# A change to a kernel

A Trainium2 kernel in raw Bass. Each change is traced through the code before it is run; then its result is given, and at the end why.

## The inputs

From the reference program:

~~~python
D_MODEL = 1024
BATCH = 1
SEQ = 1024
DEPTH = 1
DEC_BATCH = 8
DEC_SEQ = 1
PAST_LEN = 1024
PAGE_SIZE = 128
HEAD_DIM = 64
NSA_HEADS = 8
CMP_BLOCK = 32
SEL_BLOCK = 64
TOP_N = 16
WINDOW = 512
DIFF_HEADS = 4
DIFF_KV_HEADS = 2
DIFF_GROUP = DIFF_HEADS // DIFF_KV_HEADS
DIFF_VDIM = 2 * HEAD_DIM
NSA_WIDTH = NSA_HEADS * HEAD_DIM
DIFF_WIDTH = DIFF_HEADS * DIFF_VDIM
D_FF = ((8 * D_MODEL + 3 * 256 - 1) // (3 * 256)) * 256
Q_BLOCK = 128
CACHE_SIZES = (HEAD_DIM, HEAD_DIM, HEAD_DIM, HEAD_DIM, DIFF_KV_HEADS * 2 * HEAD_DIM, DIFF_KV_HEADS * DIFF_VDIM)
CACHE_W = sum(CACHE_SIZES)
WIN_W = 2 * HEAD_DIM
IN_SIZES = (NSA_WIDTH, CACHE_W, WIN_W, 3 * NSA_HEADS, DIFF_HEADS * 2 * HEAD_DIM, 2 * D_MODEL)
IN_W = sum(IN_SIZES)
FORCE_SCORE = 1e9
NEG_INF = -1e30
EPS = 1e-6
kernel_name = 'nsa_diffattn_gated_merge_step'
~~~

The reference program's inputs, by name, type and shape:

~~~text
x_prompt: float32 [1, 1024, 1024]
x_sample: float32 [8, 1, 1024]
cache_kv: float32 [1, 80, 128, 768]
state_win_kv: float32 [1, 8, 512, 128]
page_table: int32 [8, 8]
c_prompt: float32 [1, 1024]
c_sample: float32 [8, 1024]
w_ada: float32 [1, 1024, 6144]
b_ada: float32 [1, 6144]
norm1_g: float32 [1, 1024]
norm2_g: float32 [1, 1024]
w_in: float32 [1, 1024, 3992]
nsa_q_norm: float32 [1, 64]
nsa_k_norm: float32 [1, 3, 64]
nsa_cmp_wk: float32 [1, 32]
nsa_cmp_wv: float32 [1, 32]
nsa_cmp_pe: float32 [1, 32, 64]
diff_q_norm: float32 [1, 64]
diff_k_norm: float32 [1, 64]
diff_lambda: float32 [1, 4, 64]
diff_subln: float32 [1, 128]
w_br_nsa: float32 [1, 512, 1024]
w_br_diff: float32 [1, 512, 1024]
w_out: float32 [1, 1024, 1024]
w_ffn_in: float32 [1, 1024, 5632]
w_ffn_out: float32 [1, 2816, 1024]
~~~

## The kernel

This version passes the check below. Parts that the changes do not touch are left out, as marked.

~~~python
from contextlib import ExitStack
import numpy as np
import concourse.bass as bass
from concourse import mybir
F32 = mybir.dt.float32
F32R = mybir.dt.float32r
I32 = mybir.dt.int32
ALU = mybir.AluOpType
ACT = mybir.ActivationFunctionType
AX = mybir.AxisListType
ds = bass.ds
P = 128
D = 1024
KD = D // P
SEQ = 1024
TT = SEQ // P
NDEC = 8
NTOK = SEQ + NDEC
NC9 = NDEC + 1
HD = 64
NH = 8
NDH = 4
WINDOW = 512
PAST = 1024
PAGE = 128
NPAGE = PAST // PAGE
# ... lines 27 to 30 left out
C_QN, C_CK, C_CV, C_SK, C_SV, C_DK, C_DV, C_WK, C_WV, C_G, C_QD, C_M = np.cumsum(
# ... lines 32 to 37 left out
TCH = NTOK // 3
assert ZCH * NZCH == ZW and TCH * 3 == NTOK
MODC = 512
NMOD = 6 * D // MODC
class Scope:
# ... lines 43 to 55 left out
    def sb(self, name, shape, dt=F32, side=None):
        return self.stack.enter_context(self.nc.sbuf_tensor(f"{self.tag}_{name}", shape, dt, side=side or self.side))
    def ps(self, name, shape, dt=F32):
        return self.stack.enter_context(self.nc.psum_tensor(f"{self.tag}_{name}", shape, dt))
    def sem(self, name):
        self.sems.append(self.nc.alloc_semaphore(f"{self.tag}_{name}"))
        return self.sems[-1]
    def pool_sem(self, name):
        return self.nc.alloc_semaphore(f"{self.tag}_{name}")
def f32(ap):
    return ap.bitcast(F32)
def modulation_and_h(nc, io, g):
    ZC = 486
    NZ = ZW // ZC
    with Scope(nc, "mod") as s:
# ... lines 71 to 97 left out
        FIRST = 6
        units = lambda n: range(max(0, 3 * (n - FIRST)), max(0, min(2 * KD, 3 * (n - FIRST) + 3)))
        with nc.Block() as block:
# ... lines 101 to 124 left out
            def _(act):
# ... lines 126 to 137 left out
                for n in range(2 * KD):
# ... lines 139 to 143 left out
                    act.activation(hf[n % 2][:], pt[n % 3][:], ACT.Identity, bias=g.modT[:, k, NDEC:NC9],
                                   scale=aT[:, k, NDEC:NC9]).then_inc(h_sb, 1)
            @block.tensor
            def _(pe):
# ... lines 148 to 154 left out
                def mod_transposed(n):
# ... lines 156 to 158 left out
                    for q in range(4):
                        at = n * MODC + q * P
                        mm = pe.transpose(pq[:, q * NC9:(q + 1) * NC9], mod[:, at:at + P], g.ident[0:NC9, 0:NC9])
                    mm.then_inc(modT_ps, 1)
                for n in range(NMOD):
# ... lines 164 to 176 left out
                    for u in units(n):
                        k, half = u // 2, u % 2
# ... lines 179 to 195 left out
            def _(dve):
# ... lines 197 to 205 left out
                for n in range(NMOD):
# ... lines 207 to 224 left out
                    for u in units(n):
                        k, half = u // 2, u % 2
# ... lines 227 to 248 left out
def project_token_major(nc, io, g, a):
    NM6 = ZW // ZCH
    ORDER = Z_ORDER
    g.tsel = a.sb("tsel", [P, SEQ])
    g.twin = a.sb("twin", [P, WINDOW + P])
    g.tcmp = a.sb("tcmp", [P, TT * 32])
# ... lines 255 to 257 left out
    with Scope(nc, "z") as s:
# ... lines 259 to 270 left out
        units = [(n, t) for n in range(NM6) for t in range(TT)]
        turns = {u: i for i, u in enumerate((n, t) for n, t in units if n in closing)}
        with nc.Block() as block:
# ... lines 274 to 285 left out
            def _(pool):
                n = 0
                def table(out, width, pattern, base):
# ... lines 289 to 384 left out
            def _(pe):
                for u, (n, t) in enumerate(units):
# ... lines 387 to 392 left out
                    for k in range(KD):
                        for q, (x, b) in enumerate(((g.hT_hi, whi), (g.hT_lo, whi), (g.hT_hi, wlo))):
# ... lines 395 to 397 left out
NORMS = [(C_QN, NH, 0), (C_SK, 1, 8), (C_DK, 4, 9), (C_WK, 1, 13), (C_QD, 8, 14)]
NG = 22
KEYS = [(C_SK, 8, 1), (C_WK, 13, 2)] + [(C_DK + HD * i, 9 + i, 3) for i in range(4)]
def attention_tiles(g, s):
    g.oss = s.sb("oss", [P, TT, NDH])
    g.G = s.sb("G", [P, TT, 24])
    g.rows_out = s.sem("rows_out")
def prepare_keys(nc, io, g, a):
    g.kkd = a.sb("kkd", [P, 4 * SEQ], F32R)
    g.kk = [a.sb(f"kk{i}", [P, SEQ], F32R) for i in range(2)]
    g.kk += [g.kkd[:, i * SEQ:(i + 1) * SEQ] for i in range(4)]
    g.kkc = a.sb("kkc", [P, 32], F32R)
    g.vcb = a.sb("vcb", [P, 4, HD])
    with Scope(nc, "keys") as s:
# ... lines 412 to 419 left out
        pk = [s.ps(f"pk{i}", [P, SEQ]) for i in range(2)]
        pcmp = s.ps("pcmp", [32, 2, HD])
        pkc = s.ps("pkc", [P, 32])
        qs, kn, kd, kt, khi, klo, cp, cs, gat = (s.sem(n) for n in ("qs", "kn", "kd", "kt", "khi", "klo", "cp", "cs", "gat"))
        with nc.Block() as block:
            @block.scalar
            def _(act):
                act.wait_ge(cs, 3)
                act.activation(kcsq[:], kc[:], ACT.Square, accum_out=kcs[:]).then_inc(gat, 1)
                act.wait_ge(cs, 4)
                act.activation(kcs[:], kcs[:], ACT.Sqrt).then_inc(gat, 1)
                for i in range(6):
                    act.wait_ge(kt, i + 1)
                    act.activation(g.kk[i][:], pk[i % 2][:], ACT.Copy).then_inc(khi, 1)
            @block.tensor
            def _(pe):
                pe.wait_ge(cp, 1)
                for v in range(2):
# ... lines 438 to 441 left out
                    mm.then_inc(cs, 1)
                for i in range(6):
# ... lines 444 to 446 left out
                    for t in range(TT):
                        mm = pe.transpose(pk[i % 2][:, t * P:(t + 1) * P], kdup[i % 2][:, t].rearrange("p a b -> p (a b)"), g.ident[:])
                    mm.then_inc(kt, 1)
                pe.wait_ge(kd, 7)
                pe.transpose(pkc[:], kcd[:].rearrange("p a b -> p (a b)"), g.ident[0:32, 0:32]).then_inc(kt, 1)
            def low(dve, i):
                dve.wait_ge(khi, i + 1)
                dve.tensor_tensor(g.kk[i][HD:P, :], pk[i % 2][HD:P, :], f32(g.kk[i][HD:P, :]), ALU.subtract).then_inc(klo, 1)
            @block.vector
            def _(dve):
                dve.tensor_tensor(ckp[:], g.z[:, 0:TT, C_CK:C_CV], g.pe4[:].unsqueeze(1).broadcast_to([P, TT, HD]), ALU.add).then_inc(cp, 1)
                dve.memset(g.vcb[:], 0.0).then_inc(qs, 1)
                dve.wait_ge(qs, 1)
                dve.wait_ge(cs, 2)
                for h in range(4):
                    dve.tensor_copy(g.vcb[32 * h:32 * h + 32, h, :], pcmp[:, 1, :]).then_inc(qs, 1)
                dve.tensor_copy(kc[:], pcmp[:, 0, :]).then_inc(cs, 1)
                dve.wait_ge(gat, 1)
                dve.tensor_scalar(kcs[:], kcs[:], 1.0 / HD, EPS, ALU.mult, ALU.add).then_inc(cs, 1)
                for i, (c, slot, gain) in enumerate(KEYS):
                    if i >= 1:
                        dve.wait_ge(kd, i)
                    dve.tensor_tensor(knorm[:], g.z[:, 0:TT, c:c + HD],
                                      rs[:, 0:TT, slot:slot + 1].broadcast_to([P, TT, HD]), ALU.mult).then_inc(kn, 1)
                    dve.wait_ge(kn, i + 1)
                    if i >= 2:
                        dve.wait_ge(kt, i - 1)
                    gk = g.gain[:, gain + 1, :]
                    dve.tensor_tensor(kdup[i % 2][:], knorm[:].unsqueeze(2).broadcast_to([P, TT, 2, HD]),
                                      gk.unsqueeze(1).unsqueeze(1).broadcast_to([P, TT, 2, HD]), ALU.mult).then_inc(kd, 1)
                    if i >= 1:
                        low(dve, i - 1)
                low(dve, 5)
                dve.wait_ge(gat, 2)
                dve.reciprocal(kcs[:], kcs[:]).then_inc(cs, 1)
                dve.wait_ge(cs, 5)
                dve.tensor_scalar(kc[:], kc[:], kcs[:, 0:1], None, ALU.mult).then_inc(cs, 1)
                dve.wait_ge(cs, 6)
                dve.tensor_tensor(kcd[:], kc[:].unsqueeze(1).broadcast_to([32, 2, HD]),
                                  g.gain[0:32, 1:2, :].broadcast_to([32, 2, HD]), ALU.mult).then_inc(kd, 1)
                dve.wait_ge(kt, 7)
                dve.tensor_copy(g.kkc[:], pkc[:]).then_inc(cs, 1)
                dve.wait_ge(cs, 7)
                dve.tensor_tensor(g.kkc[HD:P, :], pkc[HD:P, :], f32(g.kkc[HD:P, :]), ALU.subtract).then_inc(cs, 1)
# ... lines 491 to 506 stand in the diff
        total = s.sb("total", [P, NU])
        share = s.sb("share", [P, 2, 2])
        scmp = s.sb("scmp", [P, TT, 32])
        cm = s.sb("cm", [P, TT])
        cs = s.sb("cs", [P, TT])
# ... lines 512 to 734 stand in the diff
    second = np.cumsum([0] + [n - 1 for n in groups]).tolist()
    NG2 = second[TT]
    NT = TT + NG2
    with Scope(nc, "dif") as s:
        qd = s.sb("qd", [P, TT, 2, 2, HD])
        qhi = [s.sb(f"qhi{m}", [P, SEQ], F32R) for m in range(2)]
        qlo = [s.sb(f"qlo{m}", [P, SEQ], F32R) for m in range(2)]
        prob = [s.sb(f"prob{i}", [P, SEQ]) for i in range(6)]
        probT = [s.sb(f"probT{i}", [P, TT, P]) for i in range(2)]
        nmax = s.sb("nmax", [P, NU])
        total = s.sb("total", [P, NU])
        share = s.sb("share", [P, TT, 2])
        factor = s.sb("factor", [P, 2])
        oss = g.oss
        junk = [s.sb(f"junk{i}", [P, P]) for i in range(2)]
        sc = [s.ps(f"sc{i}", [P, SEQ]) for i in range(2)]
        tp = [s.ps(f"tp{i}", [P, 512]) for i in range(2)]
        out = [s.ps(f"out{i}", [P, P]) for i in range(2)]
        q_dup, q_ps, q_hi, q_lo = s.sem("q_dup"), s.sem("q_ps"), s.sem("q_hi"), s.sem("q_lo")
        sc_full, sc_free = s.sem("sc_full"), s.sem("sc_free")
        tab, biased, p_full = s.sem("tab"), s.sem("biased"), s.sem("p_full")
        joined, shares = s.sem("joined"), s.sem("shares")
        tp_full, tp_act, tp_dve = s.sem("tp_full"), s.sem("tp_act"), s.sem("tp_dve")
        turn = s.sem("turn")
        pv_done, o_free, o_step = s.sem("pv_done"), s.sem("o_free"), s.sem("o_step")
        o_mean, o_root, o_inv, o_norm = s.sem("o_mean"), s.sem("o_root"), s.sem("o_inv"), s.sem("o_norm")
        def normalise_head(eng, j):
            o = g.z[:, :, C_QD + j * 2 * HD:C_QD + (j + 1) * 2 * HD]
            eng.wait_ge(o_inv, 1 if j < NDH - 1 else 2)
            eng.tensor_tensor(o, o, oss[:, :, j:j + 1].broadcast_to([P, TT, 2 * HD]), ALU.mult).then_inc(o_norm, 1)
            eng.wait_ge(o_norm, 2 * j + 1)
            eng.tensor_tensor(o, o, g.subln[:].unsqueeze(1).broadcast_to([P, TT, 2 * HD]), ALU.mult).then_inc(o_norm, 1)
        with nc.Block() as block:
            @block.gpsimd
            def _(pool):
                for j in range(NDH):
                    pool.wait_ge(q_ps, j * 2 + 1)
                    for m in range(2):
                        for d in range(2):
                            c = C_QD + (2 * j + m) * HD
                            pool.tensor_copy(qd[:, :, m, d, :], g.z[:, 0:TT, c:c + HD]).then_inc(q_dup, 1)
                pool.wait_ge(q_ps, NDH * 2 + 1)
                pool.sem_inc(q_dup, 4)
# ... lines 778 to 780 left out
            def _(pe):
                pe.sem_inc(pv_done, 2)
                pe.sem_inc(q_ps, 1)
                def transpose_queries(j):
                    pe.wait_ge(q_dup, j * 4 + 4)
                    for m in range(2):
                        pe.wait_ge(sc_free, j * (NU + 2) + m + 1)
                        for t in range(TT):
                            mm = pe.transpose(sc[m][:, t * P:(t + 1) * P], qd[:, t, m].rearrange("p a b -> p (a b)"), g.ident[:])
                        mm.then_inc(q_ps, 1)
                def transpose_probs(j, v):
                    nt = v + 1
                    pe.wait_ge(joined, j * TT + v + 1)
                    for gr in range(groups[v]):
                        if gr == 0:
                            pe.wait_ge(tp_act, j * TT + v + 1)
                        else:
                            pe.wait_ge(tp_dve, j * NG2 + second[v] + 1)
                        for q in range(4 * gr, min(nt, 4 * gr + 4)):
                            mm = pe.transpose(tp[gr][:, (q - 4 * gr) * P:(q - 4 * gr + 1) * P],
                                              prob[2 * (v % 3)][:, q * P:(q + 1) * P], g.ident[:])
                        mm.then_inc(tp_full, 1)
                def values(n, j, v):
                    nt = v + 1
                    pe.wait_ge(o_free, j * TT + v + 1)
                    for gr in range(groups[v]):
                        if gr == 0:
                            pe.wait_ge(tp_act, j * TT + v + 2)
                        else:
                            pe.wait_ge(tp_dve, j * NG2 + second[v] + 2)
                        for q in range(4 * gr, min(nt, 4 * gr + 4)):
                            mm = pe.matmul(out[v % 2][:], probT[v % 2][:, q, :],
                                           g.z[:, q, ds(n * 2 * HD + C_DV, 2 * HD)], start=(q == 0), stop=(q == nt - 1))
                    mm.then_inc(pv_done, 1)
                def scores(n, j, i):
                    for m in range(2):
                        pe.wait_ge(sc_free, j * (NU + 2) + 2 * i + m + 3)
                        for a, b in key_chunks((i + 1) * P):
                            for x, q in enumerate((qhi[m], qlo[m])):
                                mm = pe.matmul(sc[m][:, a:b], q[:, i * P:(i + 1) * P], g.kkd[:, ds(n * 2 * SEQ + m * SEQ + a, b - a)],
                                               start=(x == 0), stop=(x == 1))
                        mm.then_inc(sc_full, 1)
                transpose_queries(0)
                with pe.Fori(0, NDH // 2) as n:
                    for gg in range(2):
                        j = n * 2 + gg
                        for i in range(TT + 3):
# ... lines 828 to 833 left out
                            if i > 2:
                                values(n, j, i - 3)
            @block.scalar
            def _(act):
                act.sem_inc(tp_act, 1)
                act.sem_inc(o_free, 2)
                def finish(j, i):
                    act.wait_ge(pv_done, j * TT + i + 3)
                    act.activation(g.z[:, i, ds(j * 2 * HD + C_QD, 2 * HD)], out[i % 2][:], ACT.Copy, scale=share[:, i, 0:1]).then_inc(o_step, 1)
                    act.activation(junk[i % 2][:], out[i % 2][:], ACT.Square, scale=share[:, i, 0:1],
                                   accum_out=oss[:, i, ds(j, 1)]).then_inc(o_free, 1)
                def queries_hi(j):
                    for m in range(2):
                        act.wait_ge(q_ps, j * 2 + m + 2)
                        act.activation(qhi[m][:], sc[m][:], ACT.Copy).then_inc(q_hi, 1)
                queries_hi(0)
                for j in range(NDH):
                    for i in range(TT + 2):
                        if i > 1:
                            v = i - 2
                            n = min(4, v + 1)
                            act.wait_ge(tp_full, j * NT + v + second[v] + 1)
                            act.wait_ge(pv_done, j * TT + v + 1)
                            act.activation(probT[v % 2][:, 0:n, :].rearrange("p a b -> p (a b)"), tp[0][:, 0:n * P],
                                           ACT.Copy).then_inc(tp_act, 1)
                        if i < TT:
                            for m in range(2):
# ... lines 861 to 863 left out
                                act.activation(pr, pr, ACT.Exp, bias=nmax[:, u:u + 1], scale=-1.0,
                                               accum_out=total[:, u:u + 1]).then_inc(p_full, 1)
# ... lines 866 to 877 left out
            def _(dve):
# ... lines 879 to 884 left out
                def queries_lo(j):
                    for m in range(2):
                        dve.wait_ge(q_hi, j * 2 + m + 1)
                        dve.tensor_tensor(qlo[m][:], sc[m][:], f32(qhi[m][:]), ALU.subtract).then_inc(q_lo, 1)
                        dve.wait_ge(q_lo, j * 2 + m + 1)
                        dve.sem_inc(sc_free, 1)
# ... lines 891 to 943 left out
T_CMP, T_SN, T_S, T_FIRST, T_MAP, T_IDX, T_SUM, T_END = np.cumsum(
# ... lines 945 to 957 left out
def merge_branches(nc, io, g):
    KB = NH * HD // P
    with Scope(nc, "br") as s:
# ... lines 961 to 963 left out
        late = g.x2[:].rearrange("p t d -> p (t d)")
        gate = [late[:, i * 2 * NTOK:(i + 1) * 2 * NTOK].rearrange("p (b t) -> p b t", b=2) for i in range(2)]
# ... lines 966 to 970 left out
        NU = 4 * KB + 1
# ... lines 972 to 978 left out
        def oT(u):
            if u < NU - 1:
                half = slice(u % 2 * 512, u % 2 * 512 + 512)
# ... lines 982 to 1076 left out
def output_and_norm(nc, io, g):
    NU = TT + 1
    with Scope(nc, "out") as s:
# ... lines 1080 to 1109 left out
        with nc.Block() as block:
# ... lines 1111 to 1129 left out
            def _(act):
# ... lines 1131 to 1134 left out
                for t in order:
# ... lines 1136 to 1147 left out
                    elif t != "decode":
                        for k in range(KD):
# ... lines 1150 to 1154 left out
                            act.activation(hf[u % 2][:], pt[u % 3][:], ACT.Identity, bias=g.modT[:, 3 * KD + k, NDEC:NC9],
                                           scale=aT[:, k, NDEC:NC9]).then_inc(h_sb, 1)
            @block.tensor
            def _(pe):
                pe.wait_ge(w_lo, 2)
                n = 0
                for t in order:
# ... lines 1162 to 1180 left out
                    else:
                        half = int(t[-1])
# ... lines 1183 to 1250 left out
def feed_forward(nc, io, g):
    NF = D_FF // P
    NU = TT + 1
# ... lines 1254 to 1266 left out
        total = g.x2[:].rearrange("p t d -> p (t d)")[:, 0:KD * NTOK].rearrange("p (k t) -> p k t", k=KD)
# ... lines 1268 to 1427 left out
            def finish(dve):
                f = NF - 1
                dve.wait_ge(o_read, f * NO + NO + 4)
                late = total[:, :, SEQ:NTOK]
                dve.tensor_tensor(late, late, g.modT[:, 5 * KD:6 * KD, 0:NDEC], ALU.mult).then_inc(scaled_s, 1)
                bank = (pg, pv)
                for t in range(NU):
                    r = rows(t)
                    dve.wait_ge(xr_in[t], 16)
                    if t >= 2:
                        dve.wait_ge(y_out[t % 2], t // 2 * 16)
                    for c in range(2):
                        cs = slice(c * 512, (c + 1) * 512)
                        dve.wait_ge(y_ps, 2 * t + c + 1)
                        dve.tensor_tensor(y[t % 2][0:r, cs], bank[c][t % 2][0:r, :], xr[t % 4][0:r, cs], ALU.add).then_inc(y_ready, 1)
# ... lines 1443 to 1476 left out
def gates_and_decode(nc, io, g):
    NM = MC // P
    NP = NDEC // 2
    R = 16
    NW = WINDOW // P
    NY = 11
# ... lines 1483 to 1485 left out
    S_SEL, S_DIF, S_WIN, S_END = 0, NK * R, 2 * NK * R, 2 * NK * R + (NW + 1) * R
# ... lines 1487 to 1491 left out
        gate = [s.sb(f"gate{i}", [P, TCH]) for i in range(3)]
# ... lines 1493 to 1503 left out
        bias = s.sb("bias", [P, S_END])
        pos = s.sb("pos", [P, 2, NK])
        posi = s.sb("posi", [P, NK], I32)
        tab = s.sb("tab", [R, T_END])
# ... lines 1508 to 1535 left out
        ps = s.sb("ps", [P, 3, R])
        weight = s.sb("weight", [R, 8])
        o16 = s.sb("o16", [R, 5 * HD])
        early = vin[0:NDEC].rearrange("p x t c -> p (x t c)")
# ... lines 1540 to 1551 left out
        sc = s.ps("sc", [P, 512])
# ... lines 1553 to 1563 left out
        dsq_done, dsq_free, q_ready, k_ready, q_ps, kn_ps, q_done, gat = (
            s.sem(x) for x in ("dsq_done", "dsq_free", "q_ready", "k_ready", "q_ps", "kn_ps", "q_done", "gat"))
# ... lines 1566 to 1833 left out
                def score(p, y):
                    at = p * NY + y
                    c, x = y % 2, y // 2
                    pe.wait_ge(kt_sb, at + 1)
                    for q in range(4):
                        t = 4 * c + q
                        key = kT[at % 3][:, q * P:(q + 1) * P]
                        if y < 8:
                            o = S_DIF + t * R + 4 * x
                            mm = pe.matmul(sc[:, o:o + 4], key, qdb[:, p, 4 * x:4 * x + 4], start=True, stop=True)
                        elif y < 10:
                            mm = pe.matmul(sc[:, S_SEL + t * R:S_SEL + (t + 1) * R], key, qb[:, 0, p * R:(p + 1) * R], start=True, stop=True)
                        else:
                            mm = pe.matmul(sc[:, S_WIN + q * R:S_WIN + (q + 1) * R], key, qb[:, 1, p * R:(p + 1) * R], start=True, stop=True)
                    mm.then_inc(kt_used, 1)
# ... lines 1849 to 1857 left out
                def values(p, part):
                    new = lambda at: sco[0:1, at:at + R]
                    if part == 0:
                        pe.wait_ge(exps, p + 1)
                        pe.wait_ge(vnew_in, 48 * (p + 1))
                        pe.wait_ge(sv_done, p + 1)
                        for t in range(NPAGE):
                            pe.matmul(oa[0:R, 0:P], sco[:, S_SEL + t * R:S_SEL + (t + 1) * R], svc[:, :, t, :], start=(t == 0), stop=False)
                        mm = pe.matmul(oa[0:R, 0:P], new(S_SEL + NPAGE * R), vnew[:, 0:P], start=False, stop=True)
                        mm.then_inc(pv, 1)
                    elif part == 1:
                        pe.wait_ge(wv_in[p % 2], p // 2 * 32 + 32)
                        for t in range(NW):
                            pe.matmul(oa[0:R, P:2 * P], sco[:, S_WIN + t * R:S_WIN + (t + 1) * R], wval[p % 2][:, t].rearrange("p x c -> p (x c)"), start=(t == 0), stop=False)
                        pe.matmul(oa[0:R, P:2 * P], new(S_WIN + NW * R), vnew[:, P:2 * P], start=False, stop=True)
                        pe.matmul(oa[0:R, 2 * P:3 * P], pCT[:], vc[:].rearrange("p a b -> p (a b)"), start=True, stop=True)
                        pe.wait_ge(sums, p + 1)
                        for i in range(3):
                            pe.matmul(oa[0:R, 384 + i:385 + i], ps[:, i, :], ones[:, 0:1], start=True, stop=True)
                    else:
                        if part == 2:
                            pe.wait_ge(v_in, 256 * (p + 1))
                        for t in range(4 * (part - 2), 4 * (part - 1)):
                            pe.matmul(odf[0:R, :], sco[:, S_DIF + t * R:S_DIF + (t + 1) * R], vin[:, :, t, :], start=(t == 0), stop=False)
                        if part == 3:
                            pe.matmul(odf[0:R, :], new(S_DIF + NPAGE * R), vnew[:, 256:768], start=False, stop=True).then_inc(pv, 1)
# ... lines 1884 to 2021 left out
                def compressed(p):
                    dve.wait_ge(kc_ps, p + 2)
                    src = ma[0:32, 0:256].rearrange("p (x c) -> p x c", x=2)
                    link(dve.tensor_tensor(kc[:], src[:, :, 0:HD], pek[:].unsqueeze(1).broadcast_to([32, 2, HD]), ALU.add))
                    dve.tensor_copy(vc[:], ma[32:64, 0:256].rearrange("p (x c) -> p x c", x=2)[:, :, HD:2 * HD])
                    link(dve.tensor_tensor(kcq[:], kc[:], kc[:], ALU.mult))
                    link(dve.tensor_reduce(kcr[:], kcq[:], AX.X, ALU.add))
                    dve.tensor_scalar(kcr[:], kcr[:], 1.0 / HD, EPS, ALU.mult, ALU.add).then_inc(means, 1)
# ... lines 2030 to 2205 left out
        g.ident = s.sb("ident", [P, P])
# ... lines 2207 to 2288 left out
~~~

## The check

Each version is built for the chip and then run in the instruction-level simulator with its race detector on. The run must end, and the outputs must be finite and agree with the reference within bounds. A version can fail by a data race, a semaphore race, a deadlock, NaN or inf, wrong values, a read of memory that it has not written, or a refusal by the build. The simulator fills memory that was never written with NaN and refuses most reads of bytes that still belong to an earlier tile.

## Change 1, to the kernel above

~~~diff
--- before.py
+++ after.py
@@ -491,16 +491,37 @@
 def key_chunks(n):
     return [(c, min(n, c + 512)) for c in range(0, n, 512)]
 def nsa_attention(nc, io, g):
+    TILES = [7, 0, 6, 1, 5, 2, 4, 3]
     NU = 2 * TT
-    units = [(i, 0, 0, (i + 1) * P) if b == 0 else (i, 1, max(0, i - 4) * P, (i + 1) * P)
-             for i in range(TT) for b in range(2)]
-    groups = [(k1 - k0 + 511) // 512 for _, _, k0, k1 in units]
+    head_units = [(k, i, 0, 0, (i + 1) * P) if b == 0 else (k, i, 1, max(0, i - 4) * P, (i + 1) * P)
+                  for k, i in enumerate(TILES) for b in range(2)]
+    units = [(h, *x) for h in range(NH) for x in head_units]
+    UT = len(units)
+    LAG = 3
+    Q_AT, T_AT, V_AT = 10, 4, 5
+    items = []
+    for u, x in enumerate(units):
+        h, at = x[0], u % NU
+        if u == 0:
+            items.append(("queries", 0))
+        if at == 0:
+            items.append(("compressed", h))
+        if at == T_AT:
+            items.append(("turned", h))
+        if at == V_AT:
+            items.append(("blocks", h))
+        if at == Q_AT and h + 1 < NH:
+            items.append(("queries", h + 1))
+        items.append(("unit", u))
+    place = {x: n for n, x in enumerate(items)}
+    groups = [(x[5] - x[4] + 511) // 512 for x in units]
+    turned_up_to = np.cumsum([0] + groups).tolist()
     second = np.cumsum([0] + [n - 1 for n in groups]).tolist()
     VCOL = (C_SV, C_WV)
     with Scope(nc, "nsa") as s:
         qd = s.sb("qd", [P, TT, 2, HD])
-        qhi = s.sb("qhi", [P, SEQ], F32R)
-        qlo = s.sb("qlo", [P, SEQ], F32R)
+        qhi = [s.sb(f"qhi{i}", [P, SEQ], F32R) for i in range(2)]
+        qlo = [s.sb(f"qlo{i}", [P, SEQ], F32R) for i in range(2)]
         prob = [s.sb(f"prob{i}", [P, SEQ]) for i in range(4)]
         probT = [s.sb(f"probT{i}", [P, TT, P]) for i in range(2)]
         nmax = s.sb("nmax", [P, NU])
@@ -512,223 +533,215 @@
         pcT = s.sb("pcT", [P, 2, P])
         sc = [s.ps(f"sc{i}", [P, SEQ]) for i in range(2)]
         tp = [s.ps(f"tp{i}", [P, 512]) for i in range(2)]
-        out = [s.ps(f"out{i}", [P, 4, P]) for i in range(2)]
+        out = [s.ps(f"out{i}", [P, 2, P]) for i in range(2)]
         q_dup, q_ps, q_hi = s.sem("q_dup"), s.sem("q_ps"), s.sem("q_hi")
         sc_full, sc_free = s.sem("sc_full"), s.sem("sc_free")
         tab, biased, p_full = s.sem("tab"), s.sem("biased"), s.sem("p_full")
         tp_full, tp_act, tp_dve = s.sem("tp_full"), s.sem("tp_act"), s.sem("tp_dve")
-        turn = s.sem("turn")
-        pv_done, o_free, shares, o_sel = s.sem("pv_done"), s.sem("o_free"), s.sem("shares"), s.sem("o_sel")
-        c_step, c_exp, c_tp, c_ev, c_add = (s.sem(n) for n in ("c_step", "c_exp", "c_tp", "c_ev", "c_add"))
+        pv_done, o_free, shares, o_step = s.sem("pv_done"), s.sem("o_free"), s.sem("shares"), s.sem("o_step")
+        c_step, c_exp, c_ev, c_add = (s.sem(n) for n in ("c_step", "c_exp", "c_ev", "c_add"))
         NC = 8
-        TPC, PVC = 8, (8, 10)
-        LAG = 2
-        NG2 = second[NU]
-        NT = NU + NG2
         with nc.Block() as block:
             @block.sync
             def _(sp):
                 sp.wait_ge(g.rows_out, 32)
             @block.gpsimd
             def _(pool):
-                with pool.Fori(0, NH + 1) as h:
-                    pool.wait_ge(q_ps, h + 1)
+                for h in range(NH):
+                    if h:
+                        pool.wait_ge(q_ps, h)
                     for d in range(2):
-                        pool.tensor_copy(qd[:, :, d, :], g.z[:, 0:TT, ds(h * HD + C_QN, HD)]).then_inc(q_dup, 1)
+                        pool.tensor_copy(qd[:, :, d, :], g.z[:, 0:TT, C_QN + h * HD:C_QN + (h + 1) * HD]).then_inc(q_dup, 1)
             @block.tensor
             def _(pe):
-                def score(slot, c0, i, k0, k1, keys):
+                def score(slot, c0, h, i, k0, k1, keys):
                     for a, b in key_chunks(k1 - k0):
-                        for n, q in enumerate((qhi, qlo)):
+                        for n, q in enumerate((qhi[h % 2], qlo[h % 2])):
                             mm = pe.matmul(sc[slot][:, c0 + a:c0 + b], q[:, i * P:(i + 1) * P], keys[:, k0 + a:k0 + b],
                                            start=(n == 0), stop=(n == 1))
                     return mm
-                pe.sem_inc(pv_done, 2)
-                pe.sem_inc(q_ps, 1)
-                def transpose_queries(h):
-                    pe.wait_ge(q_dup, h * 2 + 2)
-                    pe.wait_ge(sc_free, h * (NU + 2) + 1)
-                    for t in range(TT):
-                        mm = pe.transpose(sc[0][:, t * P:(t + 1) * P], qd[:, t].rearrange("p a b -> p (a b)"), g.ident[:])
-                    mm.then_inc(q_ps, 1)
-                transpose_queries(0)
-                with pe.Fori(0, NH) as h:
-                    pe.wait_ge(sc_free, h * (NU + 2) + 3)
-                    for i in range(TT):
-                        mm = score(1, 32 * i, i, 0, 32, g.kkc)
-                    mm.then_inc(sc_full, 1)
-                    for u in range(NU + LAG + 1):
-                        if u < NU:
-                            i, b, k0, k1 = units[u]
-                            pe.wait_ge(sc_free, h * (NU + 2) + 3 + u)
-                            score(u % 2, 0, i, k0, k1, g.kk[b]).then_inc(sc_full, 1)
-                        if u == NU:
-                            transpose_queries(h + 1)
-                        if u == TPC:
-                            pe.wait_ge(c_step, h * NC + NC)
-                            pe.wait_ge(tp_dve, h * NG2 + 1)
-                            for half in range(2):
-                                mm = pe.transpose(tp[1][:, half * P:(half + 1) * P],
-                                                  scmp[:, 4 * half:4 * half + 4, :].rearrange("p t n -> p (t n)"), g.ident[:])
-                            mm.then_inc(c_tp, 1)
-                        if LAG <= u < NU + LAG:
-                            v = u - LAG
-                            if v == TPC:
-                                pe.wait_ge(c_ev, h + 1)
-                            i, b, k0, k1 = units[v]
-                            nt = (k1 - k0) // P
-                            pe.wait_ge(p_full, h * NU + v + 1)
-                            for gr in range(groups[v]):
-                                if gr == 0:
-                                    pe.wait_ge(tp_act, h * NU + v + 1)
-                                else:
-                                    pe.wait_ge(tp_dve, h * NG2 + second[v] + 1)
-                                for q in range(4 * gr, min(nt, 4 * gr + 4)):
-                                    mm = pe.transpose(tp[gr][:, (q - 4 * gr) * P:(q - 4 * gr + 1) * P],
-                                                      prob[v % 4][:, q * P:(q + 1) * P], g.ident[:])
-                                mm.then_inc(tp_full, 1)
-                        if u > LAG:
-                            v = u - LAG - 1
-                            i, b, k0, k1 = units[v]
-                            nt = (k1 - k0) // P
-                            if b == 0:
-                                pe.wait_ge(o_free, h * TT + i + 1)
-                            if v in PVC:
-                                pe.matmul(out[i % 2][:, 2:4, :].rearrange("p a b -> p (a b)"), pcT[:, PVC.index(v), :],
-                                          g.vcb[:].rearrange("p a b -> p (a b)"), start=True, stop=True)
-                            for gr in range(groups[v]):
-                                if gr == 0:
-                                    if v == NU - 1:
-                                        pe.wait_ge(tp_act, h * NU + v + 2)
-                                elif v == NU - 1 or groups[v + 1] == 1:
-                                    pe.wait_ge(tp_dve, h * NG2 + second[v] + 2)
-                                for q in range(4 * gr, min(nt, 4 * gr + 4)):
-                                    mm = pe.matmul(out[i % 2][:, b, :], probT[v % 2][:, q, :],
-                                                   g.z[:, k0 // P + q, VCOL[b]:VCOL[b] + P], start=(q == 0), stop=(q == nt - 1))
-                            mm.then_inc(pv_done, 1)
+                def transpose_probs(v):
+                    nt = (units[v][5] - units[v][4]) // P
+                    pe.wait_ge(p_full, v + 1)
+                    for gr in range(groups[v]):
+                        if gr == 0:
+                            if v:
+                                pe.wait_ge(tp_act, v)
+                        elif second[v]:
+                            pe.wait_ge(tp_dve, second[v])
+                        for q in range(4 * gr, min(nt, 4 * gr + 4)):
+                            mm = pe.transpose(tp[gr][:, (q - 4 * gr) * P:(q - 4 * gr + 1) * P],
+                                              prob[v % 4][:, q * P:(q + 1) * P], g.ident[:])
+                        mm.then_inc(tp_full, 1)
+                def values(v):
+                    h, k, i, b, k0, k1 = units[v]
+                    nt = (k1 - k0) // P
+                    if b == 0 and v >= 4:
+                        pe.wait_ge(o_free, v // 2 - 1)
+                    pe.wait_ge(tp_act, v + 1)
+                    for gr in range(groups[v]):
+                        if gr:
+                            pe.wait_ge(tp_dve, second[v] + 1)
+                        for q in range(4 * gr, min(nt, 4 * gr + 4)):
+                            mm = pe.matmul(out[v // 2 % 2][:, b, :], probT[v % 2][:, q, :],
+                                           g.z[:, k0 // P + q, VCOL[b]:VCOL[b] + P], start=(q == 0), stop=(q == nt - 1))
+                    mm.then_inc(pv_done, 1)
+                for n, (kind, x) in enumerate(items):
+                    slot = n % 2
+                    if n >= 2:
+                        pe.wait_ge(sc_free, n - 1)
+                    if kind == "queries":
+                        pe.wait_ge(q_dup, 2 * x + 2)
+                        for t in range(TT):
+                            mm = pe.transpose(sc[slot][:, t * P:(t + 1) * P], qd[:, t].rearrange("p a b -> p (a b)"), g.ident[:])
+                        mm.then_inc(q_ps, 1)
+                        pe.sem_inc(sc_full, 1)
+                    if kind == "compressed":
+                        pe.wait_ge(sc_free, place["queries", x] + 1)
+                        for i in range(TT):
+                            mm = score(slot, 32 * i, x, i, 0, 32, g.kkc)
+                        mm.then_inc(sc_full, 1)
+                    if kind == "turned":
+                        pe.wait_ge(c_step, x * NC + NC)
+                        for half in range(2):
+                            mm = pe.transpose(sc[slot][:, half * P:(half + 1) * P],
+                                              scmp[:, 4 * half:4 * half + 4, :].rearrange("p t n -> p (t n)"), g.ident[:])
+                        mm.then_inc(sc_full, 1)
+                    if kind == "blocks":
+                        pe.wait_ge(c_ev, x + 1)
+                        for half in range(2):
+                            mm = pe.matmul(sc[slot][:, half * 4 * HD:(half + 1) * 4 * HD], pcT[:, half, :],
+                                           g.vcb[:].rearrange("p a b -> p (a b)"), start=True, stop=True)
+                        mm.then_inc(sc_full, 1)
+                    if kind == "unit":
+                        h, k, i, b, k0, k1 = units[x]
+                        score(slot, 0, h, i, k0, k1, g.kk[b]).then_inc(sc_full, 1)
+                        if x >= LAG:
+                            transpose_probs(x - LAG)
+                        if x >= LAG + 1:
+                            values(x - LAG - 1)
+                for x in range(UT, UT + LAG + 1):
+                    if x < UT + LAG:
+                        transpose_probs(x - LAG)
+                    values(x - LAG - 1)
             @block.scalar
             def _(act):
-                act.sem_inc(tp_act, 1)
-                def queries_hi(h):
-                    act.wait_ge(q_ps, h + 2)
-                    act.activation(qhi[:], sc[0][:], ACT.Copy).then_inc(q_hi, 1)
-                queries_hi(0)
-                with act.Fori(0, NH) as h:
-                    for u in range(NU + LAG):
-                        if u >= LAG:
-                            v = u - LAG
-                            i, b, k0, k1 = units[v]
-                            n = min(4, (k1 - k0) // P)
-                            act.wait_ge(tp_full, h * NT + v + second[v] + 1)
-                            act.wait_ge(pv_done, h * NU + v + 1)
-                            act.activation(probT[v % 2][:, 0:n, :].rearrange("p a b -> p (a b)"), tp[0][:, 0:n * P],
-                                           ACT.Copy).then_inc(tp_act, 1)
-                        if u < NU:
-                            i, b, k0, k1 = units[u]
-                            act.wait_ge(biased, h * NU + u + 1)
-                            act.activation(prob[u % 4][:, 0:k1 - k0], prob[u % 4][:, 0:k1 - k0], ACT.Exp,
-                                           bias=nmax[:, u:u + 1], scale=-1.0, accum_out=total[:, u:u + 1]).then_inc(p_full, 1)
-                        if u == 2:
+                def evacuate(v):
+                    nt = (units[v][5] - units[v][4]) // P
+                    n = min(4, nt)
+                    act.wait_ge(tp_full, turned_up_to[v] + 1)
+                    if v >= 2:
+                        act.wait_ge(pv_done, v - 1)
+                    act.activation(probT[v % 2][:, 0:n, :].rearrange("p a b -> p (a b)"), tp[0][:, 0:n * P],
+                                   ACT.Copy).then_inc(tp_act, 1)
+                for n, (kind, x) in enumerate(items):
+                    if kind == "queries":
+                        act.wait_ge(q_ps, x + 1)
+                        act.activation(qhi[x % 2][:], sc[n % 2][:], ACT.Copy).then_inc(q_hi, 1)
+                    if kind == "unit":
+                        h, k, i, b, k0, k1 = units[x]
+                        if x >= LAG:
+                            evacuate(x - LAG)
+                        act.wait_ge(biased, x + 1)
+                        act.activation(prob[x % 4][:, 0:k1 - k0], prob[x % 4][:, 0:k1 - k0], ACT.Exp, bias=nmax[:, x % NU:x % NU + 1],
+                                       scale=-1.0, accum_out=total[:, x % NU:x % NU + 1]).then_inc(p_full, 1)
+                        if x % NU == 0:
                             act.wait_ge(c_step, h * NC + 2)
                             act.activation(scmp[:], scmp[:], ACT.Exp).then_inc(c_exp, 1)
-                        if u == NU:
-                            queries_hi(h + 1)
+                for v in range(UT - LAG, UT):
+                    evacuate(v)
             @block.vector
             def _(dve):
-                dve.sem_inc(sc_free, 2)
-                dve.sem_inc(o_free, 2)
-                dve.sem_inc(tp_dve, 1)
-                def finish(h, i):
-                    dve.wait_ge(pv_done, h * NU + 2 * i + 2 + 2)
-                    if i == 4:
-                        early = g.z[:, 0:4, ds(h * HD + C_QN, HD)]
-                        dve.wait_ge(o_free, h * TT + 4 + 2)
-                        dve.tensor_tensor(early, early, out[0][:, 2:4, :].rearrange("p a (b d) -> p (a b) d", d=HD), ALU.add).then_inc(c_add, 1)
-                    r = share[:, i % 2, :]
-                    dve.reciprocal(r, total[:, 2 * i:2 * i + 2]).then_inc(shares, 1)
-                    dve.wait_ge(shares, h * 2 * TT + 2 * i + 1)
-                    dve.tensor_tensor(r, r, g.G[:, i, ds(h * 3 + 1, 2)], ALU.mult).then_inc(shares, 1)
-                    dve.wait_ge(shares, h * 2 * TT + 2 * i + 2)
-                    o = g.z[:, i, ds(h * HD + C_QN, HD)]
-                    dve.tensor_scalar(o, out[i % 2][:, 0, 0:HD], share[:, i % 2, 0:1], None, ALU.mult).then_inc(o_sel, 1)
-                    dve.wait_ge(o_sel, h * (TT + 1) + i + 1)
-                    last = dve.scalar_tensor_tensor(out=o, in0=out[i % 2][:, 1, 0:HD], scalar=share[:, i % 2, 1:2], in1=o,
-                                                    op0=ALU.mult, op1=ALU.add)
-                    if i == TT - 1:
-                        last.then_inc(o_sel, 1)
-                        dve.wait_ge(o_sel, h * (TT + 1) + TT + 1)
-                        late = g.z[:, 4:TT, ds(h * HD + C_QN, HD)]
-                        last = dve.tensor_tensor(late, late, out[1][:, 2:4, :].rearrange("p a (b d) -> p (a b) d", d=HD), ALU.add)
-                    last.then_inc(o_free, 1)
-                def compressed(h, u):
+                def finish(v):
+                    h, k, i, b, k0, k1 = units[v]
+                    f, at = v // 2, v % NU - 1
+                    dve.wait_ge(pv_done, v + 1)
+                    r = share[:, f % 2, :]
+                    dve.reciprocal(r, total[:, at:at + 2]).then_inc(shares, 1)
+                    dve.wait_ge(shares, 2 * f + 1)
+                    dve.tensor_tensor(r, r, g.G[:, i, h * 3 + 1:h * 3 + 3], ALU.mult).then_inc(shares, 1)
+                    dve.wait_ge(shares, 2 * f + 2)
+                    o = g.z[:, i, C_QN + h * HD:C_QN + (h + 1) * HD]
+                    dve.wait_ge(c_add, h + 1)
+                    dve.scalar_tensor_tensor(out=o, in0=out[f % 2][:, 0, 0:HD], scalar=share[:, f % 2, 0:1], in1=o,
+                                             op0=ALU.mult, op1=ALU.add).then_inc(o_step, 1)
+                    dve.wait_ge(o_step, f + 1)
+                    dve.scalar_tensor_tensor(out=o, in0=out[f % 2][:, 1, 0:HD], scalar=share[:, f % 2, 1:2], in1=o,
+                                             op0=ALU.mult, op1=ALU.add).then_inc(o_free, 1)
+                def compressed(h, at):
                     def step(ins, k):
                         ins.then_inc(c_step, 1)
                         dve.wait_ge(c_step, h * NC + k)
                     all32 = lambda a: a[:].unsqueeze(2).broadcast_to([P, TT, 32])
-                    if u == 0:
+                    if at == 0:
                         step(dve.tensor_reduce(cm[:], scmp[:], AX.X, ALU.max), 1)
-                    if u == 1:
                         dve.tensor_tensor(scmp[:], scmp[:], all32(cm), ALU.subtract).then_inc(c_step, 1)
-                    if u == 3:
+                    if at == 1:
                         dve.wait_ge(c_exp, h + 1)
                         step(dve.tensor_tensor(scmp[:], scmp[:], g.seen[:].rearrange("p (t n) -> p t n", t=TT), ALU.mult), 3)
-                    if u == 4:
                         step(dve.tensor_reduce(cs[:], scmp[:], AX.X, ALU.add), 4)
+                    if at == 2:
                         step(dve.tensor_scalar(cm[:], cs[:], 1e-30, None, ALU.max), 5)
-                    if u == 5:
                         step(dve.reciprocal(cs[:], cm[:]), 6)
-                        gate = g.G[:, 0:TT, ds(h * 3, 1)].rearrange("p t a -> p (t a)")
-                        step(dve.tensor_tensor(cs[:], cs[:], gate, ALU.mult), 7)
-                    if u == 6:
+                        step(dve.tensor_tensor(cs[:], cs[:], g.G[:, 0:TT, h * 3:h * 3 + 1].rearrange("p t a -> p (t a)"), ALU.mult), 7)
                         dve.tensor_tensor(scmp[:], scmp[:], all32(cs), ALU.mult).then_inc(c_step, 1)
-                    if u == TPC:
-                        dve.wait_ge(c_tp, h + 1)
-                        dve.tensor_copy(pcT[:].rearrange("p a b -> p (a b)"), tp[1][:, 0:2 * P]).then_inc(c_ev, 1)
-                def halve_slopes():
-                    for t in (g.tsel, g.twin, g.tcmp):
-                        dve.tensor_scalar(t[:], t[:], 0.5, None, ALU.mult).then_inc(tab, 1)
-                def queries_lo(h):
-                    dve.wait_ge(q_hi, h + 1)
-                    dve.tensor_tensor(qlo[:], sc[0][:], f32(qhi[:]), ALU.subtract).then_inc(sc_free, 1)
-                halve_slopes()
-                queries_lo(0)
-                with dve.Fori(0, NH) as h:
-                    dve.wait_ge(tab, h * 3 + 3)
-                    dve.wait_ge(sc_full, h * (NU + 1) + 1)
-                    tn = lambda a: a.rearrange("p (t n) -> p t n", t=TT)
-                    dve.tensor_tensor(scmp[:], tn(sc[1][:, 0:TT * 32]), tn(g.tcmp[:]), ALU.add).then_inc(sc_free, 1)
-                    dve.wait_ge(sc_free, h * (NU + 2) + 4)
-                    for u in range(NU + LAG):
-                        if u < NU:
-                            i, b, k0, k1 = units[u]
-                            n = k1 - k0
-                            table = g.tsel if b == 0 else g.twin
-                            w = SEQ if b == 0 else WINDOW + P
-                            dve.wait_ge(sc_full, h * (NU + 1) + u + 2)
-                            if u < 4:
-                                dve.wait_ge(pv_done, h * NU + 2)
-                            else:
-                                v = u - 4
-                                dve.wait_ge(tp_full, h * NT + v + second[v] + groups[v])
-                            dve.sem_inc(turn, 1)
-                            dve.tensor_tensor_reduce(prob[u % 4][:, 0:n], sc[u % 2][:, 0:n], table[:, w - n:w], -1.0, 3e38,
-                                                     ALU.add, ALU.min, nmax[:, u:u + 1]).then_inc(biased, 1)
-                            dve.wait_ge(biased, h * NU + u + 1)
-                            dve.sem_inc(sc_free, 1)
-                        compressed(h, u)
-                        if u >= LAG and groups[u - LAG] == 2:
-                            v = u - LAG
-                            i, b, k0, k1 = units[v]
-                            nt = (k1 - k0) // P
-                            dve.wait_ge(tp_full, h * NT + v + second[v] + 2)
-                            dve.wait_ge(pv_done, h * NU + v + 1)
-                            dve.tensor_copy(probT[v % 2][:, 4:nt, :].rearrange("p a b -> p (a b)"),
-                                            tp[1][:, 0:(nt - 4) * P]).then_inc(tp_dve, 1)
-                        if u >= LAG + 3 and (u - LAG) % 2 == 1:
-                            finish(h, (u - LAG - 3) // 2)
-                    queries_lo(h + 1)
-                    halve_slopes()
-                    finish(h, TT - 1)
+                def second_half(v):
+                    nt = (units[v][5] - units[v][4]) // P
+                    dve.wait_ge(tp_full, turned_up_to[v] + 2)
+                    if v >= 2:
+                        dve.wait_ge(pv_done, v - 1)
+                    dve.tensor_copy(probT[v % 2][:, 4:nt, :].rearrange("p a b -> p (a b)"),
+                                    tp[1][:, 0:(nt - 4) * P]).then_inc(tp_dve, 1)
+                def halve_slopes(t):
+                    dve.tensor_scalar(t[:], t[:], 0.5, None, ALU.mult).then_inc(tab, 1)
+                for n, (kind, x) in enumerate(items):
+                    at_sc = sc[n % 2]
+                    if kind == "queries":
+                        dve.wait_ge(q_hi, x + 1)
+                        dve.tensor_tensor(qlo[x % 2][:], at_sc[:], f32(qhi[x % 2][:]), ALU.subtract).then_inc(sc_free, 1)
+                    if kind == "compressed":
+                        for t in (g.tcmp, g.tsel, g.twin):
+                            halve_slopes(t)
+                        dve.wait_ge(tab, x * 3 + 3)
+                        dve.wait_ge(sc_full, n + 1)
+                        tn = lambda a: a.rearrange("p (t n) -> p t n", t=TT)
+                        dve.tensor_tensor(scmp[:], tn(at_sc[:, 0:TT * 32]), tn(g.tcmp[:]), ALU.add).then_inc(sc_free, 1)
+                        dve.wait_ge(sc_free, n + 1)
+                    if kind == "turned":
+                        dve.wait_ge(sc_full, n + 1)
+                        dve.tensor_copy(pcT[:].rearrange("p a b -> p (a b)"), at_sc[:, 0:2 * P]).then_inc(c_ev, 1)
+                        dve.wait_ge(c_ev, x + 1)
+                        dve.sem_inc(sc_free, 1)
+                    if kind == "blocks":
+                        dve.wait_ge(sc_full, n + 1)
+                        dve.tensor_copy(g.z[:, 0:TT, C_QN + x * HD:C_QN + (x + 1) * HD],
+                                        at_sc[:, 0:TT * HD].rearrange("p (t d) -> p t d", d=HD)).then_inc(c_add, 1)
+                        dve.wait_ge(c_add, x + 1)
+                        dve.sem_inc(sc_free, 1)
+                    if kind == "unit":
+                        h, k, i, b, k0, k1 = units[x]
+                        w = SEQ if b == 0 else WINDOW + P
+                        table = g.tsel if b == 0 else g.twin
+                        dve.wait_ge(sc_full, n + 1)
+                        if x >= 4:
+                            dve.wait_ge(tp_full, turned_up_to[x - 3])
+                        dve.tensor_tensor_reduce(prob[x % 4][:, 0:k1 - k0], at_sc[:, 0:k1 - k0], table[:, w - (k1 - k0):w], -1.0, 3e38,
+                                                 ALU.add, ALU.min, nmax[:, x % NU:x % NU + 1]).then_inc(biased, 1)
+                        dve.wait_ge(biased, x + 1)
+                        dve.sem_inc(sc_free, 1)
+                        compressed(h, x % NU)
+                        if x >= LAG and groups[x - LAG] == 2:
+                            second_half(x - LAG)
+                        v = x - LAG - 2
+                        if v >= 0 and units[v][3] == 1:
+                            finish(v)
+                for x in range(UT, UT + LAG + 2):
+                    if x < UT + LAG and groups[x - LAG] == 2:
+                        second_half(x - LAG)
+                    v = x - LAG - 2
+                    if units[v][3] == 1:
+                        finish(v)
+                halve_slopes(g.tsel)
 def diff_attention(nc, io, g):
     NU = 2 * TT
     groups = [(i + 4) // 4 for i in range(TT)]
~~~

### Trace

1. The hunks, in order.
 - Top: adds `TILES`, a flat list `units` of 128 tuples, `items`, `place`, `turned_up_to`, `LAG = 3`. `qhi` and `qlo` become pairs (8 KiB more per partition).
 - PSUM: `out` shrinks from `[P, 4, P]` to `[P, 2, P]`. `turn`, `c_tp`, `o_sel` go; `o_step` comes.
 - Pool: the loop becomes eight static heads, waiting `q_ps >= h`.
 - PE: every product into `sc` becomes an item on slot `n % 2`; compressed transposes and products move from `tp[1]` and `out` to `sc`. The queries item adds `pe.sem_inc(sc_full, 1)`.
 - ACT: `evacuate` and absolute counts.
 - DVE: new `finish`, `compressed`, `second_half`, `halve_slopes(t)`; `sc_free` rises once per item.

2. Item numbers for head 0: queries 0 is item 0, compressed 1, units 0 to 3 are items 2 to 5, turned 6, unit 4 is 7, blocks 8, unit 5 is 9, units 6 to 9 are items 10 to 13, queries 1 is 14, unit 10 is 15. Each item raises `sc_free` once on DVE. PE at item n waits `sc_free >= n - 1`, that is items 0 to n-2, the last holder of the slot. Item 14 waits 13, which item 12 supplies. The slot reuse closes.

3. Space. The 8 KiB growth is visible, but the total depends on omitted allocations, so it cannot be formed. PSUM: `sc` takes 4 banks, `tp` 2, `out` 1 KiB twice. Could the two `out` tensors share a bank, so that PE writes `out[1]` while DVE reads `out[0]`? The placement is not printed. In `diff_attention` two 512-byte `out` tensors are likewise written by PE and read by ACT with a two-deep `o_free`, and that code passes. This suggests separate placement or no such report, but does not prove it. The question stays a small risk.

4. Probabilities. Unit x writes `prob[x % 4]` after `tp_full >= turned_up_to[x - 3]`, which covers the transposes of x-4. For x = 4 this is `turned_up_to[1]` = 2 (tile 7, b = 0, two groups), exactly unit 0's two increments. `transpose_probs(v)` waits `tp_act >= v` and `tp_dve >= second[v]`, which covers both earlier evacuations. `evacuate(v)` and `second_half(v)` wait `pv_done >= v - 1`, so values(v-2) has released `probT[v % 2]`. All close.

5. Output. values(4) waits `o_free >= 1`, the finish of pair 0, which used `out[0]`. The finish of v = 1 runs at x = 6 with `total[:, 0:2]`; for v = 15 the index is 14. `total` column 0 is rewritten by unit 16 on ACT only after `biased >= 17`, and DVE reached unit 16 after finish(1) had completed through later `o_step` waits. `share[:, f % 2]` is rewritten two pairs later, after `o_step` of pair f-1, which follows pair f-2's last operation on the FIFO engine. finish waits `c_add >= h + 1`, supplied by the blocks item before unit 5. This closes.

6. Compressed branch. DVE steps 1 and 2 come at unit 0, then ACT's exponential after `c_step >= 8h + 2`. Steps 3 and 4 come at unit 1 and 5 to 8 at unit 2. Turned, before unit 4, waits `c_step >= 8h + 8`. DVE copies `pcT` and raises `c_ev`, then PE multiplies. No cycle: PE needs only DVE's unit 2 at that point. The next head writes `scmp` after `c_ev` has been met. Both `blocks` halves cover 512 columns of one bank, on disjoint columns, each a single matmul with `start=True`, so the cleared bits lose nothing.

7. Tables. Each head halves all three tables before use. The last read of `tsel` and `twin` is followed by `dve.wait_ge(biased, x + 1)`, and the halvings by `dve.wait_ge(tab, x * 3 + 3)`. The final `halve_slopes(g.tsel)` gives nine halvings, as before. `twin` and `tcmp` get eight; no printed later line reads them.

8. Queries. Pool rewrites `qd` for head h after `q_ps >= h`, the transposes of head h-1. `qhi[x % 2]` is rewritten after `q_ps >= x + 1`; those transposes follow every score of head x-2 on PE, and the Trainium skill's PSUM page says matmuls complete in program order. `compressed` waits `sc_free >= place + 1`, so `qlo` is complete. This closes.

9. The count of `sc_full`. Most items raise it by `mm.then_inc(sc_full, 1)`. The queries item does this instead: `mm.then_inc(q_ps, 1)` then `pe.sem_inc(sc_full, 1)`. DVE waits `sc_full >= n + 1` for every other kind. Does the standalone increment stay behind the matmul of the previous item? The Trainium skill (PSUM, engine against sequencer instructions) says semaphore operations run on the sequencer, which waits only for earlier instructions to be dispatched, not completed.

10. Item 0 first. `sc_full` goes from 0 to 1 by the standalone increment, and nothing is in flight on it. Item 1 waits for 2, which needs the compressed matmul. Harmless.

11. Item 14 next. Items 0 to 12 give 13. Item 13, unit 9, issues `score(...).then_inc(sc_full, 1)`, intended to bring 14. DVE for unit 9 waits `sc_full >= 14`. PE goes on: transpose_probs(6) waits `p_full >= 7` and `tp_act >= 6`; values(5) waits `tp_act >= 6`; item 14 waits `sc_free >= 13` and `q_dup >= 4`. Does any of these need unit 9's score? `sc_free` 13 comes from item 12, unit 8. `p_full` 7 comes from unit 6. `tp_act` 6 comes from evacuate(5), which ACT issues at unit 8. `tp_dve` waits concern units 5 and 6. `q_dup` 4 comes from Pool after `q_ps >= 1`. None depends on item 13.

12. So the `sem_inc` of item 14 is not ordered after the completion of item 13's matmul. It may supply the fourteenth count, and DVE's wait for 14 can be met by either increment. On an early pass DVE would read `sc[1]` while PE is still writing it. The same shape returns in each of heads 0 to 6. No wait on `sc_full` or `biased` stands between the two on PE.

13. Compare the other standalone increments. DVE's `sem_inc(sc_free, 1)` always follows a wait on its own result: `biased`, `c_ev` or `c_add`. After the queries item, DVE's attached `sc_free` increment precedes a `tensor_tensor_reduce` on a strict FIFO engine, whose `biased` is awaited before the next `sem_inc`. That orders both. Only PE's increment lacks such a wait.

14. Weighing. Slots, outputs, tables and the compressed branch close by their waits. The `out` placement is a minor possibility. The standing fault is `pe.sem_inc(sc_full, 1)` at item 14, racing with the attached increment of item 13 for the wait at 14. The order is missing on every schedule, though its values may often come out right. A detector that follows ordering between increments and waits should report it as a semaphore race, ahead of the data race it would permit. The remaining doubt is whether the detector counts PE's program order as ordering the two increments.

Verdict before the run: it fails with a semaphore race (chance of passing: 24 in 100).

### Result

The version failed with a semaphore race.

~~~text
SemaphoreRace: PE (I-8175) increments semaphore 237:nsa_sc_full from 14 to 15 and is not ordered after DVE (I-11215)'s wait for it >= 14, which can be met by PE (I-8153) (incremented it to 14) and also by this update: on hardware the wait may pass after either.
~~~

## Trying a fix

Step 12 found it. I-8175 is item 14's `pe.sem_inc(sc_full, 1)`, moving 14 to 15; I-8153 is item 13's score; I-11215 is DVE's wait for 14. The count must follow PE's completions, so the first query transpose carries it; every `n + 1` wait stays valid.

~~~diff
--- before.py
+++ after.py
@@ -595,6 +595,7 @@
                         for t in range(TT):
                             mm = pe.transpose(sc[slot][:, t * P:(t + 1) * P], qd[:, t].rearrange("p a b -> p (a b)"), g.ident[:])
+                            if t == 0:
+                                mm.then_inc(sc_full, 1)
                         mm.then_inc(q_ps, 1)
-                        pe.sem_inc(sc_full, 1)
                     if kind == "compressed":
                         pe.wait_ge(sc_free, place["queries", x] + 1)
~~~

Every `sc_full` increment now rides on a TensorE instruction, and these complete in program order, so item 14's count follows item 13's. Each queries item still adds one, and no tile grows. The remaining risk is a hidden fault: DVE's attached `sc_free` of a queries item is followed by a standalone one, ordered only through the later `biased` wait, and the placement of the two `out` tensors is unprinted. These weigh little against a closed fault. Chance of passing: 80 in 100.

The patched version passed the check.

The pass confirms the cause: with the increment on the first query transpose, `sc_full` rises as PE's instructions complete, and the queries item still adds its one count. The patch cures the fault. It adds no wait and gives up no part of the change. Neither risk in the forecast, `sc_free` or the `out` placement, was reported. The patched version was not run on a chip. The printed lines show no second place to mend.

## Why change 1 failed

For a wait for at least a count, an increment that the wait did not count is safe when it is ordered after the wait, or after the increments that the wait counted. The standalone `sem_inc` had neither order. Before the change, `sc_full` was raised only by score matmuls, and the query transposes raised `q_ps` alone, so completion order on PE protected the wait.

A chip may be harmed (not run). The Trainium skill's PSUM page says that a sequencer increment waits only for dispatch, not completion, so DVE could read unfinished scores in `sc[1]` and could collide with PE in a bank.

The trace in hindsight. Steps 11 and 12 decided it. One detail is false. Step 11 says "`tp_dve` waits concern units 5 and 6". Unit 5 is tile 6, b = 1, 640 columns, two groups. Unit 6 is tile 1, b = 0, 256 columns, one group, so `transpose_probs(6)` has no `tp_dve` wait and only `values(5)` has one. The conclusion stands. The result settles step 14's doubt: PE's program order does not excuse the standalone increment. Step 3's doubt about `out` placement rested on unprinted allocation; the patched version keeps those `out` tensors, and no bank fault was reported.

To carry over. When a standalone `sem_inc` raises a semaphore that engine instructions also raise, check that it cannot meet a wait for their counts before they complete. Where it can, order it after those completions or after the wait itself; here, attaching it to a transpose on the same engine did the first.
